# A change to a kernel

A Trainium2 kernel in raw Bass. Each change is traced through the code before it is run; then its result is given, and at the end why.

## The inputs

From the reference program:

~~~python
D_MODEL = 1024
BATCH = 1
SEQ = 512
DEPTH = 2
DEC_BATCH = 8
DEC_SEQ = 16
PAST_LEN = 256
CHUNK = 64
WINDOW = 128
WINDOW_CHUNKS = WINDOW // CHUNK
H_A = 8
KV_A = 2
G_A = H_A // KV_A
HD_A = 64
H_B = 8
Q_LORA = 384
KV_LORA = 256
NOPE_B = 64
ROPE_B = 32
HALF_B = ROPE_B // 2
V_B = 64
ROPE_THETA = 10000.0
N_BUCKETS = 32
MAX_DISTANCE = 128
D_FF = int(math.ceil(8 * D_MODEL / 3 / 256)) * 256
EPS = 1e-6
QBLOCK = 128
NEG = -1e30
SPLITS = [H_A * HD_A, KV_A * HD_A, KV_A * HD_A, Q_LORA, KV_LORA, ROPE_B, D_MODEL, D_MODEL]
D_IN = sum(SPLITS)
SPLIT_IDX = [int(i) for i in np.cumsum(SPLITS)[:-1]]
kernel_name = 'hybrid_swa_sink_mla_streaming_step'
_drawn_inputs = setup_inputs
def setup_inputs(seed: int = 0) -> dict:
    key = jax.random.key(seed)
    ks = jax.random.split(key, 24)
    def nrm(i, shape, scale):
        return jax.random.normal(ks[i], shape, jnp.float32) * scale
    wrows = min(WINDOW, PAST_LEN)
    return {
        'x_prompt': nrm(0, (BATCH, SEQ, D_MODEL), 1.0),
        'x_sample': nrm(1, (DEC_BATCH, DEC_SEQ, D_MODEL), 1.0),
        'cache_a_k': nrm(2, (DEPTH, DEC_BATCH, wrows, KV_A, HD_A), 1.0),
        'cache_a_v': nrm(3, (DEPTH, DEC_BATCH, wrows, KV_A, HD_A), 1.0),
        'cache_b_ckv': nrm(4, (DEPTH, DEC_BATCH, PAST_LEN, KV_LORA), 1.0),
        'cache_b_kpe': nrm(5, (DEPTH, DEC_BATCH, PAST_LEN, ROPE_B), 1.0),
        'rel_table': nrm(6, (N_BUCKETS, H_A), 0.5),
        'g_mix': 1.0 + nrm(7, (DEPTH, D_MODEL), 0.01),
        'w_in': nrm(8, (DEPTH, D_MODEL, D_IN), D_MODEL ** -0.5),
        'sink_a': nrm(9, (DEPTH, H_A), 0.5),
        'g_cq': 1.0 + nrm(10, (DEPTH, Q_LORA), 0.01),
        'w_uq': nrm(11, (DEPTH, Q_LORA, H_B * (NOPE_B + ROPE_B)), Q_LORA ** -0.5),
        'g_ckv': 1.0 + nrm(12, (DEPTH, KV_LORA), 0.01),
        'w_ukv': nrm(13, (DEPTH, KV_LORA, H_B * (NOPE_B + V_B)), KV_LORA ** -0.5),
        'w_oa': nrm(14, (DEPTH, H_A * HD_A, D_MODEL), (H_A * HD_A) ** -0.5),
        'w_ob': nrm(15, (DEPTH, H_B * V_B, D_MODEL), (H_B * V_B) ** -0.5),
        'w_out': nrm(16, (DEPTH, D_MODEL, D_MODEL), D_MODEL ** -0.5),
        'g_ffn': 1.0 + nrm(17, (DEPTH, D_MODEL), 0.01),
        'w_gate': nrm(18, (DEPTH, D_MODEL, D_FF), D_MODEL ** -0.5),
        'w_up': nrm(19, (DEPTH, D_MODEL, D_FF), D_MODEL ** -0.5),
        'w_down': nrm(20, (DEPTH, D_FF, D_MODEL), D_FF ** -0.5),
        'g_final': 1.0 + nrm(21, (D_MODEL,), 0.01),
    }
def setup_inputs(seed=0):
    import zlib
    import numpy as np
    out = dict(_drawn_inputs(seed))
    spreads = {}
    factors = {'g_mix': 5.52,
     'sink_a': 64.0,
     'g_cq': 8.0,
     'g_ckv': 5.74,
     'g_ffn': 5.419,
     'g_final': 30.078}
    for name, (base, spread) in spreads.items():
        noise = np.random.default_rng([zlib.crc32(name.encode()), seed]).standard_normal(out[name].shape)
        drawn = base * np.exp(spread * noise) if base else spread * noise
        out[name] = __import__('jax').numpy.asarray(drawn.astype(out[name].dtype))
    for name, factor in factors.items():
        out[name] = (out[name] * factor).astype(out[name].dtype)
    return out
~~~

## The kernel

This version passes the check below. Parts that the changes do not touch are left out, as marked.

~~~python
import math
from contextlib import ExitStack
import numpy as np
import concourse.bass as bass
from concourse import mybir
F32 = mybir.dt.float32
F32R = mybir.dt.float32r
ALU = mybir.AluOpType
ACT = mybir.ActivationFunctionType
AX = mybir.AxisListType
P = 128
D_MODEL, DEPTH = 1024, 2
# ... lines 13 to 23 left out
KD = D_MODEL // P
KQ, KC = Q_LORA // P, KV_LORA // P
# ... lines 26 to 30 left out
KEYS_A = SEEN + DEC_SEQ
KEYS_B = PAST + DEC_SEQ
REL = 192
FF_PASSES = [5, 4, 4, 4, 5]
FF_LEAD = 4
PAIRS = D_FF // P - FF_LEAD
KH = KD // 2
# ... lines 38 to 47 left out
UNIT_FF = UNIT_OUT + KD
UNIT_DOWN = UNIT_FF + 2 * FF_LEAD
UNITS = UNIT_DOWN + KD * len(FF_PASSES)
TILE_UQ = N_IN
UQ_TILES = 2 + H_B // 2
UQ_AT = [(0, 0), (0, KQ), (1, 0), (1, KQ), (2, 0), (2, KQ)]
TILE_UK = TILE_UQ + UQ_TILES
TILE_UV = TILE_UK + H_B // 2
TILE_MERGE = TILE_UV + N_QT
TILE_OUT = TILE_MERGE + 2 * KD
TILE_FF = TILE_OUT + KD
# ... lines 59 to 65 stand in the diff
RANGES = ((0, CUT), (CUT, T))
POOL_Y = (2, 5)
DVE_Y = ((0, 2), (3, 5), (6, 7), (7, 8))
CREDIT = 2
GROUP_A = 4
GROUPS_SA = DEC_BATCH // GROUP_A
J_A, J_SA, J_B, J_SB = 0, N_CHUNK, N_CHUNK + GROUPS_SA, N_CHUNK + GROUPS_SA + N_QT * H_B
# ... lines 73 to 76 left out
assert UNITS % 2 == 0 and TILES % 2 == 0 and UNIT_MERGE % 2 == 0
# ... lines 78 to 106 left out
    first = sum(FF_PASSES[:p]) - FF_LEAD if p else 0
# ... lines 108 to 153 left out
    def __init__(self, sem, per_layer, first=0):
        self.sem, self.per_layer, self.first, self.n, self.base = sem, per_layer, first, 0, None
# ... lines 156 to 171 left out
def build(nc, io):
    with ExitStack() as ctx:
# ... lines 174 to 182 left out
        def sem(name):
            return ctx.enter_context(nc.semaphore(name))
        xT = keep("xT", [P, KD, T])
        h_off = arena[0]
        h_hi, h_lo = keep("h_hi", [P, KD, T], F32R), keep("h_lo", [P, KD, T], F32R)
        w_raw = keep("w_raw", [P, 2, KD * P])
        w_hi, w_lo = keep("w_hi", [P, 2, KD * P], F32R), keep("w_lo", [P, 2, KD * P], F32R)
        ident, ones = keep("ident", [P, P]), keep("ones", [P, P])
        rope_cos, rope_sin, rope_sign = keep("rope_cos", [P, T]), keep("rope_sin", [P, T]), keep("rope_sign", [P, 1])
        rstd = keep("rstd", [P, T])
# ... lines 193 to 223 left out
        cq_raw = at("cq_raw", [P, KQ, T], F32, A0 + 4 * T * 4)
# ... lines 225 to 294 left out
        def part_source(i, o):
            if o in part_raw:
                return part_raw[o][:, :]
            unit, half = raw_part[o]
# ... lines 299 to 303 left out
        psS = ctx.enter_context(nc.psum_tensor("psS", [P, 2, 512], F32))
# ... lines 305 to 311 left out
        x_loaded = [sem(f"x_loaded{k}") for k in range(KD)]
# ... lines 313 to 317 left out
        w_loaded = [sem("w_loaded0"), sem("w_loaded1")]
        s_w_hi, s_w_lo, w_started = sem("w_hi_made"), sem("w_lo_made"), sem("unit_started")
        acc_full, s_evac = sem("acc_full"), sem("evacuated")
        s_h, s_xsum, s_csum = sem("h_ready"), sem("xsum_ready"), sem("csum_ready")
# ... lines 322 to 344 left out
        front_loaded, s_front_hi, s_front_lo = sem("front_loaded"), sem("front_hi_made"), sem("front_lo_made")
# ... lines 346 to 361 left out
        def window_bank(s, g):
            return psS[:, g, s * 2 * P:(s + 1) * 2 * P]
        def window_out(j):
            return slice(j % 2 * 2 * P, (j % 2 + 1) * 2 * P)
        def sample_cols(i):
            return slice(i * KEYS_A, (i + 1) * KEYS_A)
        def four_samples(t):
            return t[:, 0:GROUP_A * KEYS_A].rearrange("p (b n) -> p b n", b=GROUP_A)
        def score_bank(j):
            return psS[:, j % 2, :] if (j - J_B) % 4 < 2 else acc[:, 1, j % 2, :]
        def turned(j):
            return (pT if j >= J_SB or j % 4 < 2 else pT_far)[:, j % 2, :]
        def acc2(m):
            return acc[:, m % 2, :, 0:HALF]
# ... lines 376 to 379 left out
        def two(ap):
            return ap.rearrange("p (a b) -> p a b", a=2)
        def free3(ap):
            return ap.rearrange("p (a b) -> p a b", b=P)
        def wait_alone(engine, sem_, value):
            engine.wait_ge(sem_, value)
            engine.sem_inc(waits_counted, 1)
        block = ctx.enter_context(nc.Block())
        @block.sync
# ... lines 389 to 398 stand in the diff
                sp.wait_ge(s_w_hi, n - 1)
                sp.wait_ge(s_w_lo, n - 1)
                sp.dma_start(w_raw[:, slot, 0:cols], io["w"][n][:, 0:cols]).then_inc(w_loaded[slot], 16)
            def pair_converted(now, unit):
                sp.wait_ge(s_sum, 4 * now + (4 if unit == 0 else 3))
                sp.wait_ge(s_part_lo, max(OPERAND[now, A11], OPERAND[now, A12]) if unit == 0 else OPERAND[now, A22])
            def load_pair(l, i, unit):
                r = raw_of(i)
                sp.dma_start(raw[r][:, unit, :], io["w_pairs"][l * PAIRS + i][:, unit, :]).then_inc(pair_loaded[r][unit], 16)
            def loads(l, first, count):
                with sp.Fori(0, count // 2) as i:
                    for s in range(2):
                        load(l * UNITS + i * 2 + (first + s), s)
# ... lines 412 to 429 left out
            for l in range(DEPTH):
                for n in range(AHEAD_RAW + (2 if l == 0 else 0), AHEAD_RAW + 4):
                    load(l * UNITS + n, n % 2)
                sp.wait_ge(s_evac, l * TILES + (CREDIT + 1))
# ... lines 434 to 442 left out
                for n in range(N_IN + 2, UNIT_UQ + 3):
# ... lines 444 to 446 left out
                    if n == N_IN + 6:
                        wait_alone(sp, s_kpe, l + 1)
                        sp.wait_ge(s_evac, l * TILES + (CREDIT + N_IN))
# ... lines 450 to 454 left out
                for n in range(UNIT_UQ + 3, UNIT_GB + 2):
# ... lines 456 to 466 left out
                    if n == UNIT_GB:
                        sp.wait_ge(acc_full, l * TILES + TILE_UK)
                        sp.dma_start(kB[NOPE:QK_B, :, :], kpeT[NOPE:QK_B, 0:SEQ].unsqueeze(1).to_broadcast([ROPE, H_B, SEQ])
                                     ).then_inc(s_spread, 16)
                sp.wait_ge(s_evac, l * TILES + (CREDIT + TILE_MERGE))
# ... lines 472 to 516 left out
                for i in range(PAIRS):
                    for u in range(2):
                        if i == 0 or (i > 1 and turn_of(i - 1) is not None):
                            sp.wait_ge(s_w_hi, l * UNITS + (plain - 1 + u))
                            sp.wait_ge(s_w_lo, l * UNITS + (plain - 1 + u))
                        elif i == 1:
                            sp.wait_ge(acc_full, l * TILES + TILE_DOWN)
# ... lines 524 to 533 left out
            for part, (t0, t1) in enumerate(RANGES):
                for n, (a, b) in enumerate(DVE_Y):
                    sp.wait_ge(s_y, len(DVE_Y) * part + n + 1)
                    sp.dma_start(io["yT"][:, a:b, t0:t1], xT[:, a:b, t0:t1]).then_inc(y_out, 16)
# ... lines 538 to 541 left out
        def _(pool):
            pool.memset(eps[:, :], EPS).then_inc(consts_made, 1)
            def lows(first, count):
                with pool.Fori(0, count // 2) as i:
                    for s in range(2):
                        pool.wait_ge(s_w_hi, i * 2 + (first + s + 1))
# ... lines 548 to 550 left out
                        ins.then_inc(s_w_lo, 1)
            def low(n, cols=KD * P, tiles_done=None):
                pool.wait_ge(s_w_hi, n + 1)
                if tiles_done is None:
                    pool.wait_ge(w_started, n)
                else:
                    pool.wait_ge(acc_full, tiles_done)
                for a, b in ((0, cols // 2), (cols // 2, cols)):
                    ins = pool.tensor_tensor(w_lo[:, n % 2, a:b], w_raw[:, n % 2, a:b], w_hi[:, n % 2, a:b], ALU.subtract)
                ins.then_inc(s_w_lo, 1)
            def sums(l, i):
# ... lines 562 to 564 left out
                src = raw[raw_of(i)]
# ... lines 566 to 586 left out
            for part, (t0, t1) in enumerate(RANGES):
                pool.wait_ge(s_xg, KD + part)
                pool.wait_ge(spread_copied, part + 1)
                for k in POOL_Y:
                    pool.tensor_tensor(xT[:, k, t0:t1], xT[:, k, t0:t1], rstd[:, t0:t1], ALU.mult).then_inc(s_y_pool, 1)
        @block.scalar
        def _(act):
            sqr, sqt = Signal(s_sq, 5 + 2 * KD, KD), Signal(s_sqrt, 4)
            def high(l, k, i=None, each=0, cols=KD * P, tiles_done=None):
                slot, pair = k % 2, k // 2
                loaded = l * (16 * UNITS // 2) + 16 * (pair + 1)
                used = l * UNITS + k
                if i is not None:
                    loaded, used = loaded + i * (8 * each), used + i * each
                act.wait_ge(w_loaded[slot], loaded)
                if tiles_done is None:
                    act.wait_ge(w_started, used)
                else:
                    act.wait_ge(acc_full, l * TILES + tiles_done)
                act.activation(w_hi[:, slot, 0:cols], w_raw[:, slot, 0:cols], ACT.Copy).then_inc(s_w_hi, 1)
            made = [0]
            def part_high(l, i, o):
# ... lines 609 to 613 left out
                else:
                    unit = raw_part[o][0]
                    act.wait_ge(pair_loaded[raw_of(i)][unit], 16 * RAW_USE[now])
                if i > 0:
                    act.wait_ge(s_product, PRODUCT[now - 1, o])
                elif o == A11:
                    act.wait_ge(acc_full, l * TILES + TILE_FF)
                else:
                    act.wait_ge(acc_full, l * TILES + TILE_DOWN)
                act.activation(part_hi[o][:, :], part_source(i, o), ACT.Copy).then_inc(s_part_hi, 1)
            def next_high(n, c):
                act.activation(h_hi[:, c, :], xT[:, c, :], ACT.Copy, scale=g_norm[:, n, c:c + 1]).then_inc(s_hhi, 1)
            def p1_copy(l, i):
# ... lines 627 to 630 left out
                act.activation(half_p1[(i + 1) % 2][:, 0:HALF], bank_a[bank_set(i)], ACT.Copy).then_inc(s_p1, 1)
# ... lines 632 to 639 left out
            def act_high(l, i):
                act.wait_ge(s_times, l * PAIRS + i + 1)
                act.activation(two(act_hi[:, act_block(i), :]), halves(0), ACT.Copy).then_inc(s_ahi, 1)
            def norm_high(l, k):
                act.wait_ge(s_norm, (l * KH + k) * 2 + 1)
                act.activation(b11_hi[:, k, :], rows[k % 2][:, 0, :], ACT.Copy).then_inc(s_nhi, 1)
                act.wait_ge(s_norm, (l * KH + k) * 2 + 2)
                act.activation(two(b2_hi[:, k, :]), rows_of(rows, k, 1), ACT.Copy).then_inc(s_nhi, 1)
            def mixed_high(l, k):
                act.wait_ge(s_mixed, (l * KH + k) * 3 + 2)
                act.activation(two(t12_hi[:, k, :]), rows_of(mixed, k, 0), ACT.Copy).then_inc(s_nhi, 1)
                act.wait_ge(s_mixed, (l * KH + k) * 3 + 3)
                act.activation(two(t34_hi[:, k, :]), rows_of(mixed, k, 1), ACT.Copy).then_inc(s_nhi, 1)
            def lead_root(l):
# ... lines 654 to 658 left out
                act.activation(two(rstd[:, :]), psS[:, :, 0:HALF], ACT.Copy).then_inc(s_lead_copied, 1)
                high(l, UNIT_FF + 2)
            def lead_silu(l, t):
                act.wait_ge(s_evac, l * TILES + (CREDIT + TILE_FF + 2 * t + 1))
                act.activation(half_p1[0][:, :], half_p1[0][:, :], ACT.Silu).then_inc(s_silu, 1)
            def lead_high(l, t):
                act.wait_ge(s_evac, l * TILES + (CREDIT + TILE_FF + 2 * t + 2))
                act.activation(act_hi[:, t, :], half_p1[0][:, :], ACT.Copy).then_inc(s_ahi, 1)
# ... lines 667 to 696 left out
            def cycle(l, i):
# ... lines 698 to 702 left out
                if turn is not None:
                    high(l, UNIT_DOWN + KD * turn, cols=FF_PASSES[turn] * P)
                elif not last:
# ... lines 706 to 708 left out
                if turn is not None:
                    high(l, UNIT_DOWN + KD * turn + 1, cols=FF_PASSES[turn] * P, tiles_done=TILE_DOWN + KD * turn)
# ... lines 711 to 714 left out
                if turn is not None:
                    for c in range(2, KD):
                        high(l, UNIT_DOWN + KD * turn + c, cols=FF_PASSES[turn] * P)
                    part_high(l, i + 1, A11)
                if not last:
                    part_high(l, i + 1, S2)
                    part_high(l, i + 1, A12)
                    part_high(l, i + 1, S3)
                else:
                    p = len(FF_PASSES) - 1
                    high(l, UNIT_DOWN + KD * p, cols=FF_PASSES[p] * P)
# ... lines 726 to 760 stand in the diff
            act.wait_ge(consts_made, 2)
            def exps(l, j, parts, width, src, with_sink):
                act.wait_ge(s_maxed, l * JOBS + (j + 1))
                s = j % 2
                for i in range(parts):
                    last = act.activation(width(probs, s, i), src(i), ACT.Exp, bias=nm[:, s, i:i + 1],
                                          accum_out=den[:, s, i:i + 1])
# ... lines 768 to 770 left out
            def turn(l, j, pieces):
                act.wait_ge(s_turned, l * JOBS + (j + 1))
                for rows, cols in pieces:
                    last = act.activation((turned(j) if j >= J_B else pT[:, j % 2, :])[0:rows, cols], psT[0:rows, cols], ACT.Copy)
                last.then_inc(s_pT, 1)
            def out_copy(l, j, dst, src, seen=None):
                act.wait_ge(s_pv, l * JOBS + (j + 1 if seen is None else seen))
                act.activation(dst, src, ACT.Copy).then_inc(s_o, 1)
# ... lines 779 to 837 left out
            def jobs(l, first, last, exp, turn, out, lead):
                exp(l, first)
                for j in range(first, last):
                    if j + 1 < last:
                        exp(l, j + 1)
                    if j == first and lead == GATE_B:
                        high(l, gate_unit(lead) + 1)
# ... lines 845 to 851 left out
                    if gate_started(j) is not None:
                        high(l, gate_unit(gate_started(j)) + 1)
                out(l, last - 1)
                if gate_ended(last - 1) is not None:
                    sigmoid(l, gate_ended(last - 1))
            for l in range(DEPTH):
                sqr.layer(l)
                sqt.layer(l)
# ... lines 860 to 870 stand in the diff
                        sqr.fire(act.activation(sum_c[:, :], cq_raw[:, 0, :], ACT.Square))
                    elif m in (2, 3):
                        if m == 2:
                            act.wait_ge(s_cq_scaled, l * 2 + 2)
                        else:
                            act.wait_ge(s_evac, l * TILES + (CREDIT + m))
                        sqr.fire(act.activation(sq[:, (m - 1) % 2, :], cq_raw[:, m - 1, :], ACT.Square))
                    elif m == 4:
                        act.wait_ge(stat_done, l * 4 + 2)
                    if m in (4, 5):
                        act.wait_ge(s_evac, l * TILES + (CREDIT + m))
                        sqr.fire(act.activation(sum_c[:, :] if m == 4 else sq[:, 1, :], ckvT[:, m - 4, :], ACT.Square))
                    if m == 6:
                        root(l, 2, psU, rstd_c, KV_LORA)
                    if 2 < m < N_IN - 1:
                        high(l, m + AHEAD_HI)
                    if m == 4:
                        root(l, 1, psS, rstd_q, Q_LORA)
                for r in range(4):
                    act.wait_ge(s_vprep, l * 4 + (r + 1))
                    if r < 2:
                        act.activation(vwin[:, 4 * r:4 * r + 4, :], free3(bank[r]), ACT.Copy).then_inc(s_vprep_c, 1)
                    else:
                        act.activation(va_c[SEEN:KEYS_A, 4 * (r - 2):4 * (r - 1), :], free3(bank[r])[0:DEC_SEQ],
                                       ACT.Copy).then_inc(s_vprep_c, 1)
# ... lines 896 to 898 left out
                for t, (u, block_) in enumerate(UQ_AT):
                    if block_ == 0:
                        high(l, UNIT_UQ + u + 1)
                    if t >= 2:
                        act.wait_ge(acc_full, l * TILES + (TILE_UQ + t + 1))
# ... lines 904 to 906 left out
                for c in range(H_B // 2):
                    act.wait_ge(acc_full, l * TILES + (TILE_UK + c + 1))
                    act.activation(kB[0:NOPE, 2 * c + 1, :], acc[NOPE:P, c % 2, 0, :], ACT.Copy).then_inc(s_kcopy, 1)
# ... lines 910 to 912 left out
                for r in range(8):
# ... lines 914 to 922 left out
                    else:
                        if r == 4:
                            act.wait_ge(s_cvn_zero, l + 1)
                        act.activation(cvn[0:DEC_SEQ, 2 * (r - 4):2 * (r - 3), :],
                                       bank[r - 4][0:DEC_SEQ].rearrange("p (b n) -> p b n", b=2), ACT.Copy).then_inc(s_sprep_c, 1)
                jobs(l, J_SB, JOBS, exp_b, turn_b, out_b, GATE_SB)
                act.wait_ge(s_obs, l + 1)
                act.activation(obT[:, :, SEQ:T], free3(psS[:, 0, :]), ACT.Copy).then_inc(s_obs_c, 1)
                act.wait_ge(s_obs_c, l + 1)
                for k in range(8):
                    act.activation(o_hi[:, k, :], o_all[:, k, :], ACT.Copy).then_inc(s_ohi, 1)
# ... lines 934 to 940 left out
                for c in range(KD):
                    high(l, UNIT_OUT + c + AHEAD_HI)
                    act.wait_ge(s_evac, l * TILES + (CREDIT + TILE_OUT + c + 1))
                    if c >= 3:
                        act.wait_ge(s_h, l * 2 * KD + (KD + c - 1))
# ... lines 946 to 952 left out
                unit, tile = UNIT_DOWN + KD * p, TILE_DOWN + KD * p
                if True:
                    if l == DEPTH - 1:
# ... lines 956 to 958 left out
                        for c in range(KD):
                            if c < KD - 2:
                                high(l, unit + c + 2, cols=n_k * P)
                            for n, (t0, t1) in enumerate([(0, T)] if c < KD - 1 else [(0, CUT), (CUT, T)]):
                                if c < KD - 1:
                                    act.wait_ge(s_evac, l * TILES + (CREDIT + tile + c + 1))
# ... lines 965 to 973 left out
                    else:
                        for c in range(KD):
                            high(l, unit + c + 2, cols=(n if c < KD - 2 else KD) * P)
                            act.wait_ge(s_evac, l * TILES + (CREDIT + tile + c + 1))
                            if c >= 3:
                                act.wait_ge(s_h, l * 2 * KD + (2 * KD + c - 1))
# ... lines 980 to 984 left out
            def token_root(part):
                t0, t1 = RANGES[part]
                act.wait_ge(s_tokens, part + 1)
                act.activation(rstd5[:, t0 // P:t1 // P], psU[:, 1 - part, t0 // P:t1 // P], ACT.Sqrt, bias=eps[:, 0:1],
                               scale=1.0 / D_MODEL).then_inc(s_tok_root, 1)
                act.activation(xT[:, KD - 1, t0:t1], xT[:, KD - 1, t0:t1], ACT.Copy,
                               scale=g_norm[:, 2 * DEPTH, KD - 1:KD]).then_inc(s_xg, 1)
            def copy_spread(part):
                t0, t1 = RANGES[part]
                act.wait_ge(s_spread_again, part + 1)
                act.activation(rstd[:, t0:t1], acc[:, 0, part, 0:t1 - t0], ACT.Copy).then_inc(spread_copied, 1)
# ... lines 996 to 999 left out
            for part, (t0, t1) in enumerate(RANGES):
                for n, k in enumerate(POOL_Y):
                    act.wait_ge(s_y_pool, len(POOL_Y) * part + n + 1)
                    act.dma_start(io["yT"][:, k, t0:t1], xT[:, k, t0:t1]).then_inc(y_out, 16)
        @block.tensor
        def _(pe):
            def unit_ready(n):
                pe.wait_ge(s_w_lo, n + 1)
            def tile_free(m):
                pe.wait_ge(s_evac, m + 1)
# ... lines 1010 to 1014 left out
            def bias_table():
                pe.wait_ge(table_loaded, 32)
                pe.matmul(psU[0:8, 0, 0:REL], table[:, :], onehot[:, :], start=True, stop=True).then_inc(rel_done, 1)
# ... lines 1018 to 1081 left out
            def score_b(l, j):
                if j == J_B + 2:
                    pe.wait_ge(s_evac, l * TILES + (CREDIT + TILE_MERGE))
# ... lines 1085 to 1221 left out
            def pair(l, i, unit, tile_, hi, lo, n_k, last_wait=None):
# ... lines 1223 to 1229 left out
            def token_sums(src, first, last_, start, stop, half=1):
                for j in range(first, last_):
                    out = pe.matmul(psU[:, half, j:j + 1], src[:, j * P:(j + 1) * P], ones[:, 0:1], start=start and j == first,
                                    stop=stop, skip_group_check=True)
                return out
            def first_pair(l, unit, tile_, h_seen, sums):
                for s in range(2):
                    unit_ready(l * UNITS + (unit + s))
                    tile_free(l * TILES + (tile_ + s))
                    for k in range(KD):
# ... lines 1240 to 1242 left out
                        if s == 0 and k == KD - 1:
                            pe.wait_ge(s_lead_diag, l + 1)
                            for half in range(2):
                                last = pe.matmul(psS[:, half, 0:HALF], ones[:, :], lead_diag[:, half * HALF:(half + 1) * HALF],
                                                 start=True, stop=True)
                            last.then_inc(s_lead_spread, 1)
                        if s == 0:
                            pe.wait_ge(s_h, h_seen + (k + 1))
                        for w, x, s0, s1 in ((w_hi, h_hi, k == 0, False), (w_hi, h_lo, False, False), (w_lo, h_hi, False, k == KD - 1)):
                            for half in range(2):
                                last = pe.matmul(acc[:, s, half, 0:HALF], w[:, s, k * P:(k + 1) * P],
                                                 x[:, k, half * HALF:(half + 1) * HALF], start=s0, stop=s1)
                                if s0 and half == 0:
# ... lines 1256 to 1279 stand in the diff
                        if s0 and half == 0:
                            last.then_inc(w_started, 1)
# ... lines 1282 to 1295 stand in the diff
            def sum_of_cq(l):
                pe.wait_ge(s_csum, l * 2 + 1)
                pe.wait_ge(s_sqrt, l * 4 + 1)
                reduce_sum(sum_c, psS)
            def sum_of_ckv(l):
                pe.wait_ge(s_csum, l * 2 + 2)
                pe.wait_ge(rel_copied, 1)
                reduce_sum(sum_c, psU)
            def in_tile(l, m, between=None):
                unit_ready(l * UNITS + m)
                tile_free(l * TILES + m)
                passes(m, m % 2, [(k, h_hi[:, k, :], h_lo[:, k, :]) for k in range(KD)], True, None,
                       None if between is None else lambda: between(l))
            def passes(m, slot, blocks, starts, last_wait=None, between=None):
                for a, (bi, xh, xl) in enumerate(blocks):
# ... lines 1311 to 1315 left out
                    whi, wlo = w_hi[:, slot, bi * P:(bi + 1) * P], w_lo[:, slot, bi * P:(bi + 1) * P]
# ... lines 1317 to 1323 left out
                last.then_inc(acc_full, 1)
            def down(l, p):
                unit, tile_ = UNIT_DOWN + KD * p, TILE_DOWN + KD * p
# ... lines 1327 to 1334 left out
            def two_tiles(l, unit, tile_, n_k, seen, early):
                for s, blocks in ((0, range(n_k - 1)), (1, range(early)), (0, range(n_k - 1, n_k)), (1, range(early, n_k))):
# ... lines 1337 to 1350 left out
                    if blocks[-1] == n_k - 1:
                        last.then_inc(acc_full, 1)
            products = [0]
            def product(l, i, o):
# ... lines 1355 to 1358 left out
                out, xh, xl, cols, fresh = {
# ... lines 1360 to 1363 left out
                if o == A11 and i == 0:
                    pe.wait_ge(s_evac, l * TILES + (CREDIT + TILE_DOWN - 1))
# ... lines 1366 to 1368 left out
                elif o == A11 and now >= 2:
                    pe.wait_ge(s_silu_a, now - 1)
                    pe.wait_ge(s_last_two, now - 1)
                    if y == 0:
                        pe.wait_ge(s_evac, l * TILES + (CREDIT + TILE_DOWN + KD * sum(1 for j in range(i) if turn_of(j) is not None)))
                elif o == S1 and i == 0:
                    pe.wait_ge(s_evac, l * TILES + (CREDIT + TILE_DOWN))
# ... lines 1376 to 1379 left out
                elif o == A22:
                    pe.wait_ge(s_u3, now + 1)
                elif o == S4:
                    pe.wait_ge(s_c22, now + 1)
                pe.wait_ge(s_part_lo, OPERAND[now, o])
                for k in range(KH):
                    whi, wlo = part_hi[o][:, k * P:(k + 1) * P], part_lo[o][:, k * P:(k + 1) * P]
                    for w, x, s0, s1 in ((whi, xh, k == 0, False), (whi, xl, False, False), (wlo, xh, False, k == KH - 1)):
                        last = pe.matmul(out, w, x[:, k, cols], start=fresh and s0, stop=s1, skip_group_check=True)
                last.then_inc(s_product, 1)
            def last_tiles(l, unit, tile_, n_k):
                u, m = l * UNITS + unit, l * TILES + tile_
                unit_ready(u)
                tile_free(m)
                passes(tile_, unit % 2, [(k, act_hi[:, k, :], act_lo[:, k, :]) for k in range(n_k)], True)
                unit_ready(u + 1)
                tile_free(m + 1)
                s = (unit + 1) % 2
                for part, (t0, t1) in enumerate([(0, CUT), (CUT, T)]):
                    for k in range(n_k):
                        whi, wlo = w_hi[:, s, k * P:(k + 1) * P], w_lo[:, s, k * P:(k + 1) * P]
                        for w, x, s0, s1 in ((whi, act_hi, k == 0, False), (whi, act_lo, False, False),
                                             (wlo, act_hi, False, k == n_k - 1)):
                            last = pe.matmul(acc[:, (tile_ + 1) % 2, part, 0:t1 - t0], w, x[:, k, t0:t1], start=s0, stop=s1)
                    last.then_inc(s_part, 1)
# ... lines 1405 to 1411 stand in the diff
                in_tile(l, 6, sum_of_ckv)
                in_tile(l, 7)
                with pe.Fori(0, 2) as i:
                    pair(l, i, 8, 8, h_hi, h_lo, KD)
                pe.wait_ge(s_evac, T0 + (CREDIT + KQ + KC + 3))
                pe.wait_ge(s_sqrt, l * 4 + 3)
# ... lines 1418 to 1428 left out
                pe.wait_ge(s_evac, T0 + (CREDIT + N_IN))
# ... lines 1430 to 1447 left out
                for c in range(H_B // 2):
# ... lines 1449 to 1461 left out
                    last.then_inc(acc_full, 1)
                unit_ready(l * UNITS + (UNIT_UKV + 1))
                for t in range(N_QT):
# ... lines 1465 to 1475 left out
                    last.then_inc(acc_full, 1)
# ... lines 1477 to 1559 left out
        def _(dve):
# ... lines 1561 to 1589 left out
            def fill(l, m):
                dve.wait_ge(acc_full, l * TILES + (m + 1))
            def split(src, hi, lo, s):
                then(chain, dve.tensor_copy(hi, src))
                then(s, dve.tensor_tensor(lo, src, hi, ALU.subtract))
            dve.memset(ones[:, :], 1.0).then_inc(consts_made, 1)
            dve.wait_ge(consts_made, 2)
            for n in range(CREDIT):
                dve.memset(nm[:, 0, n:n + 1], 0.0).then_inc(s_evac, 1)
# ... lines 1599 to 1629 stand in the diff
            assert count == PROLOGUE_CHAIN
            chain.first = count
            dve.wait_ge(const_loaded, 16 * 8)
            def invert(l, k, t, alone=False):
                dve.wait_ge(s_sqrt, l * 4 + (k + 1))
                then(chain, dve.reciprocal(t[:, :], t[:, :]), alone)
            def add_square(l, k, i, total, s):
# ... lines 1637 to 1640 left out
            def window_step(l, a, b):
                if a is not None:
                    s, lo = a % 2, CHUNK if a == 0 else 0
                    dve.wait_ge(s_scored, l * JOBS + (a // 2 * 2 + 2 if a < J_SA else a + 1))
                    if a < J_SA:
                        n, v, sink = 4, free3(probs[:, s, :])[:, :, lo:], sink_p[:, l, :]
                        for g in range(KV_A):
                            q = slice(2 * g, 2 * g + 2)
# ... lines 1649 to 1669 left out
                if b is not None:
# ... lines 1671 to 1673 left out
                    cols = P - lo if b < J_SA else KEYS_A
# ... lines 1675 to 1732 left out
            def part_low(l, i, o):
# ... lines 1734 to 1736 left out
                dve.tensor_tensor(part_lo[o][:, :], part_source(i, o), part_hi[o][:, :], ALU.subtract).then_inc(s_part_lo, 1)
# ... lines 1738 to 1757 left out
            def last_two(l, i):
# ... lines 1759 to 1762 left out
                dve.tensor_tensor(four[:, 1:3, :], banks_bd[bank_set(i)], two(half_p1[(i + 1) % 2][:, :]), ALU.add).then_inc(s_last_two, 1)
# ... lines 1764 to 1782 left out
            def mix_rows(l, k):
                n, src, dst = (l * KH + k) * 3, rows[k % 2], mixed[k % 2]
# ... lines 1785 to 1787 left out
                dve.tensor_tensor(dst[:, :, :].rearrange("p (a b) t -> p b a t", b=2)[:, 0],
                                  src[:, :, :].rearrange("p (a b) t -> p b a t", b=2)[:, 1], src[:, 0:2, :], ALU.subtract).then_inc(s_mixed, 1)
                dve.wait_ge(s_mixed, n + 1)
                dve.tensor_tensor(dst[:, 1, :], src[:, 3, :], dst[:, 0, :], ALU.subtract).then_inc(s_mixed, 1)
                dve.wait_ge(s_mixed, n + 2)
                dve.tensor_tensor(dst[:, 3, :], src[:, 2, :], dst[:, 1, :], ALU.subtract).then_inc(s_mixed, 1)
            def norm_low(l, k):
                dve.wait_ge(s_nhi, nhi_count(l, k, 1))
                dve.tensor_tensor(b11_lo[:, k, :], rows[k % 2][:, 0, :], b11_hi[:, k, :], ALU.subtract).then_inc(s_nlo, 1)
                dve.wait_ge(s_nhi, nhi_count(l, k, 2))
                dve.tensor_tensor(two(b2_lo[:, k, :]), rows_of(rows, k, 1), two(b2_hi[:, k, :]), ALU.subtract).then_inc(s_nlo, 1)
            def mixed_low(l, k):
                dve.wait_ge(s_mixed, (l * KH + k) * 3 + 3)
                dve.wait_ge(s_nhi, nhi_count(l, k, 3))
                dve.tensor_tensor(two(t12_lo[:, k, :]), rows_of(mixed, k, 0), two(t12_hi[:, k, :]), ALU.subtract).then_inc(s_nlo, 1)
                dve.wait_ge(s_nhi, nhi_count(l, k, 4))
                dve.tensor_tensor(two(t34_lo[:, k, :]), rows_of(mixed, k, 1), two(t34_hi[:, k, :]), ALU.subtract).then_inc(s_nlo, 1)
# ... lines 1805 to 1810 left out
            def lead_weight(l, n):
                unit, slot = l * UNITS + UNIT_FF + n, (UNIT_FF + n) % 2
                dve.wait_ge(s_w_hi, unit + 1)
                dve.wait_ge(w_started, unit)
                dve.tensor_tensor(w_lo[:, slot, :], w_raw[:, slot, :], w_hi[:, slot, :], ALU.subtract).then_inc(s_w_lo, 1)
# ... lines 1816 to 1922 left out
            for l in range(DEPTH):
# ... lines 1924 to 1927 left out
                for j in range(2):
                    dve.wait_ge(s_evac, l * TILES + (CREDIT + j + 1))
# ... lines 1930 to 2018 left out
                with dve.Fori(0, KD // 2) as i:
# ... lines 2020 to 2022 left out
                    for cc in range(2):
                        pair = tmp[2 * cc:2 * cc + 2]
                        dve.wait_ge(gates_in[cc], l * (16 * KD) + i * 32 + 32)
                        for q in range(2):
                            dve.wait_ge(acc_full, l * TILES + i * 4 + (TILE_MERGE + 2 * cc + q + 1))
# ... lines 2028 to 2053 left out
                tile_, unit = TILE_DOWN + KD * p, UNIT_DOWN + KD * p
# ... lines 2055 to 2103 left out
def _weight_units(w_in, w_uq, w_ukv, w_oa, w_ob, w_out, w_gate, w_up, w_down):
# ... lines 2105 to 2108 left out
    for l in range(DEPTH):
        n = l * UNITS
        wi = w_in[l].reshape(KD, P, -1)
        cols = [cut[3] + P * j + np.arange(P) for j in range(KQ)] + [cut[4] + P * j + np.arange(P) for j in range(KC)]
# ... lines 2113 to 2129 left out
        for (u, first), w in zip(UQ_AT, tiles):
# ... lines 2131 to 2158 left out
        for count in FF_PASSES:
# ... lines 2160 to 2209 left out
    io = {k: nc.dram_tensor(f"in_{k}", v.shape, F32, kind="ExternalInput").ap() for k, v in arrays.items()}
# ... lines 2211 to 2233 left out
~~~

## The check

Each version is built for the chip and then run in the instruction-level simulator with its race detector on. The run must end, and the outputs must be finite and agree with the reference within bounds. A version can fail by a data race, a semaphore race, a deadlock, NaN or inf, wrong values, a read of memory that it has not written, or a refusal by the build. The simulator fills memory that was never written with NaN and refuses most reads of bytes that still belong to an earlier tile.

## Change 1, to the kernel above

~~~diff
--- before.py
+++ after.py
@@ -59,7 +59,6 @@
 TILE_DOWN = TILE_FF + 2 * FF_LEAD
 TILES = TILE_DOWN + KD * len(FF_PASSES)
 AHEAD_RAW, AHEAD_HI = 4, 2
-LEAD = 5
 FRONT = KD // 2 * P
 WARM_UP = 11
 CUT = 3 * P
@@ -389,10 +388,11 @@
         def _(sp):
             sp.dma_start(w_raw[:, 0, 0:FRONT], io["w"][0][:, 0:FRONT]).then_inc(front_loaded, 16)
             sp.dma_start(g_norm[:, :, :], io["g_norm"]).then_inc(g_loaded, 16)
+            sp.dma_start(xT[:, 1, :], io["xT"][:, 1, :]).then_inc(x_loaded[1], 16)
             sp.dma_start(w_raw[:, 0, FRONT:KD * P], io["w"][0][:, FRONT:KD * P]).then_inc(w_loaded[0], 16)
+            for k in (4, 6, 7):
+                sp.dma_start(xT[:, k, :], io["xT"][:, k, :]).then_inc(x_loaded[k], 16)
             sp.dma_start(w_raw[:, 1, :], io["w"][1]).then_inc(w_loaded[1], 16)
-            for k in range(KD // 2, KD):
-                sp.dma_start(xT[:, k, :], io["xT"][:, k, :]).then_inc(x_loaded[k], 16)
             sp.dma_start(table[:, :], io["rel_table"]).then_inc(table_loaded, 16)
             sp.dma_start(onehot[:, :], io["onehot"]).then_inc(table_loaded, 16)
             def load(n, slot, cols=KD * P):
@@ -726,35 +726,44 @@
                     high(l, UNIT_DOWN + KD * p + 1, cols=FF_PASSES[p] * P, tiles_done=TILE_DOWN + KD * p)
                     silu_second(l, i)
                     act_high(l, i)
-            def root(l, k, src, dst, n, unit=None):
+            def root_table(l, k):
                 if l * 4 + k > 0:
                     act.wait_ge(s_warm, l * 4 + k)
                 act.activation(warm[:, :], eps[:, :], ACT.Sqrt).then_inc(s_warm, 1)
+            def raw_tile(l, j):
+                act.wait_ge(acc_full, l * TILES + (j + 1))
+                act.activation(two(cq_raw[:, j, :]), acc2(j), ACT.Copy).then_inc(s_evac, 1)
+            def root(l, k, src, dst, n, unit=None):
+                root_table(l, k)
                 if unit is not None:
                     high(l, unit)
+                root_of(l, k, src, dst, n)
+            def root_of(l, k, src, dst, n):
                 act.wait_ge(stat_done, l * 4 + (k + 1))
                 sqt.fire(act.activation(two(dst[:, :]), src[:, :, 0:HALF], ACT.Sqrt, bias=eps[:, 0:1], scale=1.0 / n))
-            for k in range(KD // 2):
+            for k in (0, 2, 3, 5):
                 act.dma_start(xT[:, k, :], io["xT"][:, k, :]).then_inc(x_loaded[k], 16)
-            def first_hi(n):
-                act.wait_ge(w_loaded[n], 16)
-                act.activation(w_hi[:, n, :], w_raw[:, n, :], ACT.Copy).then_inc(s_w_hi, 1)
+            def first_hi(n, front):
+                cols = slice(0, FRONT) if front else slice(FRONT, KD * P)
+                act.activation(w_hi[:, n, cols], w_raw[:, n, cols], ACT.Copy).then_inc(s_front_hi if front else s_w_hi, 1)
             def first_square(k):
                 act.activation(sq_all[:, k, :], xT[:, k, :], ACT.Square).then_inc(s_sq, 1)
             act.wait_ge(front_loaded, 16)
-            act.activation(w_hi[:, 0, 0:FRONT], w_raw[:, 0, 0:FRONT], ACT.Copy).then_inc(s_front_hi, 1)
+            first_hi(0, True)
             act.wait_ge(g_loaded, 16)
             for k in range(KD):
                 if k == KD // 2 - 1:
                     act.wait_ge(w_loaded[0], 16)
-                    act.activation(w_hi[:, 0, FRONT:KD * P], w_raw[:, 0, FRONT:KD * P], ACT.Copy).then_inc(s_w_hi, 1)
-                if k == LEAD:
-                    first_hi(1)
+                    first_hi(0, False)
                 act.wait_ge(x_loaded[k], 16)
                 act.activation(h_hi[:, k, :], xT[:, k, :], ACT.Copy, scale=g_norm[:, 0, k:k + 1]).then_inc(s_hhi, 1)
-                if k >= 4:
-                    first_square(k - 4)
-            for k in range(KD - 4, KD):
+            act.wait_ge(w_loaded[1], 16)
+            first_hi(1, True)
+            first_hi(1, False)
+            for k in range(KD):
+                if k == 2:
+                    act.wait_ge(acc_full, 1)
+                    high(0, AHEAD_HI)
                 first_square(k)
             act.wait_ge(rel_done, 1)
             act.activation(rel_row[:, :], psU[0:8, 0, 0:REL], ACT.Copy).then_inc(rel_copied, 1)
@@ -860,11 +869,17 @@
                 for m in range(N_IN):
                     if m == 0:
                         act.wait_ge(acc_full, l * TILES + 1)
-                        high(l, AHEAD_HI)
-                        for j in range(2):
-                            act.wait_ge(acc_full, l * TILES + (j + 1))
-                            act.activation(two(cq_raw[:, j, :]), acc2(j), ACT.Copy).then_inc(s_evac, 1)
-                        root(l, 0, psS, rstd, D_MODEL, 1 + AHEAD_HI)
+                        if l > 0:
+                            high(l, AHEAD_HI)
+                        act.activation(two(cq_raw[:, 0, :]), acc2(0), ACT.Copy).then_inc(s_evac, 1)
+                        if l > 0:
+                            raw_tile(l, 1)
+                            root(l, 0, psS, rstd, D_MODEL, 1 + AHEAD_HI)
+                        else:
+                            root_table(l, 0)
+                            high(l, 1 + AHEAD_HI)
+                            raw_tile(l, 1)
+                            root_of(l, 0, psS, rstd, D_MODEL)
                         high(l, 2 + AHEAD_HI)
                     elif m == 1:
                         act.wait_ge(s_cq_scaled, l * 2 + 1)
@@ -1256,24 +1271,24 @@
                                     last.then_inc(w_started, 1)
                     last.then_inc(acc_full, 1)
             def lead_block(l, s, k, h_seen):
-                first = l == 0 and s == 0
+                if l > 0:
+                    if k == 0:
+                        unit_ready(l * UNITS + s)
+                    if s == 0:
+                        pe.wait_ge(s_h, h_seen + (k + 1))
+                elif k == 0:
+                    pe.wait_ge(s_front_hi, s + 1)
+                elif k == KD // 2:
+                    unit_ready(s)
                 if k == 0:
-                    if not first:
-                        unit_ready(l * UNITS + s)
                     tile_free(l * TILES + s)
-                if first and k == 0:
-                    pe.wait_ge(s_front_hi, 1)
-                if first and k == KD // 2:
-                    unit_ready(0)
-                if first:
+                if l == 0 and s == 0:
                     pe.wait_ge(s_hhi, k + 1)
-                elif s == 0:
-                    pe.wait_ge(s_h, h_seen + (k + 1))
                 for w, x, s0, s1 in ((w_hi, h_hi, k == 0, False), (w_hi, h_lo, False, False), (w_lo, h_hi, False, k == KD - 1)):
-                    if first and x is h_lo:
+                    if l == 0 and s == 0 and x is h_lo:
                         pe.wait_ge(s_h, k + 1)
-                    if first and w is w_lo and k == 0:
-                        pe.wait_ge(s_front_lo, 1)
+                    if l == 0 and k == 0 and w is w_lo:
+                        pe.wait_ge(s_front_lo, s + 1)
                     for half in range(2):
                         last = pe.matmul(acc[:, s, half, 0:HALF], w[:, s, k * P:(k + 1) * P],
                                          x[:, k, half * HALF:(half + 1) * HALF], start=s0, stop=s1)
@@ -1282,14 +1297,11 @@
                 if k == KD - 1:
                     last.then_inc(acc_full, 1)
             def lead_pair(l, h_seen):
-                lag = LEAD if l == 0 else KD
-                for k in range(KD + lag):
-                    if l == 0 and k == KD - 1:
-                        bias_table()
-                    if k >= lag:
-                        lead_block(l, 1, k - lag, h_seen)
-                    if k < KD:
-                        lead_block(l, 0, k, h_seen)
+                for s in range(2):
+                    for k in range(KD):
+                        if l == 0 and s == 1 and k == KD - 1:
+                            bias_table()
+                        lead_block(l, s, k, h_seen)
             def sum_of_x(l):
                 pe.wait_ge(s_xsum, l * 2 + 1)
                 reduce_sum(sum_x, psS)
@@ -1405,7 +1417,9 @@
             for l in range(DEPTH):
                 T0 = l * TILES
                 lead_pair(l, l * 2 * KD)
-                in_tile(l, 2, sum_of_x)
+                if l == 0:
+                    sum_of_x(l)
+                in_tile(l, 2, sum_of_x if l > 0 else None)
                 in_tile(l, 3)
                 in_tile(l, 4, sum_of_cq)
                 in_tile(l, 5)
@@ -1599,31 +1613,27 @@
                 dve.wait_ge(s_evac, n + 1)
             dve.wait_ge(g_loaded, 16)
             count = 0
-            def first_lo(n):
-                dve.wait_ge(s_w_hi, n + 1)
-                dve.tensor_tensor(w_lo[:, n, :], w_raw[:, n, :], w_hi[:, n, :], ALU.subtract).then_inc(s_w_lo, 1)
+            def first_lo(n, front):
+                dve.wait_ge(s_front_hi if front else s_w_hi, n + 1)
+                cols = slice(0, FRONT) if front else slice(FRONT, KD * P)
+                dve.tensor_tensor(w_lo[:, n, cols], w_raw[:, n, cols], w_hi[:, n, cols],
+                                  ALU.subtract).then_inc(s_front_lo if front else s_w_lo, 1)
             def first_add(k):
                 dve.wait_ge(s_sq, k + 1)
                 if k > 1:
                     dve.wait_ge(dve_chain, k - 1)
                 a = dve.tensor_tensor(sum_x[:, :], sq_all[:, 0, :] if k == 1 else sum_x[:, :], sq_all[:, k, :], ALU.add)
                 a.then_inc(s_xsum if k == KD - 1 else dve_chain, 1)
-            dve.wait_ge(s_front_hi, 1)
-            dve.tensor_tensor(w_lo[:, 0, 0:FRONT], w_raw[:, 0, 0:FRONT], w_hi[:, 0, 0:FRONT], ALU.subtract).then_inc(s_front_lo, 1)
+            first_lo(0, True)
             for k in range(KD):
                 if k == KD // 2 - 1:
-                    dve.wait_ge(s_w_hi, 1)
-                    dve.tensor_tensor(w_lo[:, 0, FRONT:KD * P], w_raw[:, 0, FRONT:KD * P], w_hi[:, 0, FRONT:KD * P],
-                                      ALU.subtract).then_inc(s_w_lo, 1)
-                if k == LEAD:
-                    first_lo(1)
+                    first_lo(0, False)
                 dve.wait_ge(s_hhi, k + 1)
                 dve.scalar_tensor_tensor(h_lo[:, k, :], xT[:, k, :], g_norm[:, 0, k:k + 1], h_hi[:, k, :],
                                          ALU.mult, ALU.subtract).then_inc(s_h, 1)
-                if k >= 6:
-                    first_add(k - 5)
-                    count += 1
-            for k in range(3, KD):
+            first_lo(1, True)
+            first_lo(1, False)
+            for k in range(1, KD):
                 first_add(k)
                 count += k < KD - 1
             dve.wait_ge(s_h, KD)
~~~

### Trace

1. The hunks in order.
 - `LEAD` is removed.
 - SP queue: xT blocks 1, 4, 6, 7 are loaded among the first weight loads, each with its own `x_loaded[k]`.
 - ACT: `root` is split into `root_table` and `root_of`, and `raw_tile` is new. The ACT queue loads xT 0, 2, 3, 5. `first_hi` works in halves, with unit 1's front on `s_front_hi`. Squares follow, and `high(0, 2)` now sits before square 2.
 - ACT, layer loop m == 0: for l == 0, tile 0 is evacuated first, then table, `high(0,3)`, tile 1 and root.
 - PE: `lead_block` uses `s_front_hi`/`s_front_lo` for both units. `lead_pair` runs tile 0 and then tile 1. `sum_of_x` comes before tile 2 in layer 0.
 - DVE: `first_lo` works in halves, unit 1 comes after all `h_lo`, and the adds come last.

2. Names and loads. The printed uses of `LEAD` all go (ACT loop, PE lag, DVE loop). xT: SP has {1,4,6,7} and ACT has {0,2,3,5}, so all eight blocks are loaded once. ACT waits `x_loaded[k]` at 16 before each use, and DVE reads xT behind `s_hhi`. Closed.

3. Do the halves cover unit 1? FRONT = 4*128 = 512. `first_hi(1, True)` writes columns 0:512 with `s_front_hi` 2, and `first_hi(1, False)` writes 512:1024 with `s_w_hi` 2. ACT waits `w_loaded[1]` 16 first. PE tile 1 waits `s_front_hi` 2 at k = 0, `s_front_lo` 2 before the first `w_lo`, and `unit_ready(1)`, that is `s_w_lo >= 2`, at k = 4. Blocks 0 to 3 read columns below 512. Coverage is right as long as each count means what it says.

4. Is there a cycle in layer 0? ACT does squares 0 and 1, then `acc_full` 1, then `high(0,2)` with `w_loaded[0]` 32 and `w_started` 2. Tile 0 needs `s_evac` 1, front and rest of unit 0, and `s_h` 1 to 8, and none of these depends on the squares. Tile 1's first matmul needs `s_front_hi` 2 and `s_evac` 2 (the CREDIT memsets), and gives `w_started` 2. The load of unit 2 needs `s_w_hi` 1 and `s_w_lo` 1. All are reachable, and ACT continues to the squares.

5. Next, `rel_done` comes from `bias_table` at s = 1, k = 7. ACT evacuates tile 0 (`s_evac` 3). PE runs `sum_of_x` after `s_xsum` 1, whose eight squares are already issued. Then tile 2 needs `s_evac` 3 and unit 2. It gives `w_started` 3, which frees `high(0,3)`, and `raw_tile(0,1)` raises `s_evac` to 4 for tile 3. `root_of` has its `stat_done`. No cycle appears.

6. DVE chain count. Before: two adds counted in the first loop, plus k = 3 to 6, makes 6. Now k = 1 to 6 makes 6. `first_add(k)` waits `dve_chain` k-1, and the last add goes to `s_xsum`. The prologue count agrees.

7. Is w_hi slot 0 safe under `high(0,2)`? `acc_full` 1 shows that tile 0 is finished. The DVE reads of w_hi slot 0 ended before `s_w_lo` 1, which PE waited for at tile 0's k = 4. Closed by that wait. For w_hi slot 1, `high(0,3)` waits `w_started` 3. Tile 2 starts after tile 1, which needed `s_w_lo` 2, so the same suspicion moves on to that count.

8. Who can raise `s_w_lo` to 2? DVE raises it in `first_lo(0, False)` and `first_lo(1, False)`. Pool raises it for later units: `lows` has `pool.wait_ge(s_w_hi, i * 2 + (first + s + 1))` and ends `ins.then_inc(s_w_lo, 1)`. Its middle lines are left out, but the printed sibling `low` waits `s_w_hi` n+1 and `w_started` n. For unit 2 these are `s_w_hi` 3 and `w_started` 2. The question is whether they still imply DVE's second increment.

9. The old chain. `w_started` 2 came from the first matmul of unit 1, behind `unit_ready(1)`, hence `s_w_lo >= 2`. At that time only DVE could have supplied both counts. Pool's increment for unit 2 was therefore ordered after DVE's two. The general rule held too, for n of 2 or more: a started unit n-1 implied n low halves.

10. The new chain. The first matmul of unit 1 has k = 0, s0 true and w = `w_hi`. Before it PE passes `s_front_hi` 2 and `tile_free(1)`, plus tile 0's waits (`s_w_lo` 1, `s_front_lo` 1, `s_h` 8). It fires `w_started` 2 before the `s_front_lo` 2 wait. Nothing there follows `first_lo(1, True)` or `first_lo(1, False)`, which DVE issues after its eighth `h_lo`.

11. Does another edge close it? ACT's `high(0,2)` is behind `acc_full` 1, `w_started` 2 and `w_loaded[0]` 32. The load behind the last waits only `s_w_hi` 1 and `s_w_lo` 1 (`n - 1` with n = 2). ACT takes no later wait on DVE before firing `s_w_hi` 3. Squares 0 and 1 have no wait. So Pool may subtract unit 2 and raise `s_w_lo` while DVE's second half of unit 1 is pending. The Trainium skill's overview says that the engines run in parallel and synchronize only through semaphores, so DVE's being usually earlier gives no order.

12. Consequence. With `s_w_lo` at 1 from DVE, Pool's unit 2 increment can make it 2. PE's `unit_ready(1)` at k = 4 then passes before w_lo slot 1 columns 512:1024 exist. SP's load of unit 3 waits `s_w_hi` 2 and `s_w_lo` 2 too, and could overwrite w_raw slot 1 under DVE's read. In a typical timing DVE's two subtractions finish well before Pool has unit 2, so values would be right, yet the wait of 2 can be met by different increments.

13. Remaining places. In layer 1 `lead_block` keeps `unit_ready` at k = 0 and `s_h` for s = 0, and `raw_tile(1,1)` precedes the root as before. `s_front_lo` and `s_front_hi` each have one incrementing engine. `bias_table` writes psU and `sum_of_x` writes psS, in PE order. These close.

14. Forecast: no deadlock and no wrong value on an ordinary schedule. The fault met first is the unordered pair of increments on `s_w_lo`, from DVE for unit 1 and Pool for unit 2, against the waits for 2. The remaining doubt is the left-out middle of `lows`, which could hold another wait. The data races in step 12 follow from the semaphore race.

Verdict before the run: it fails with a semaphore race (chance of passing: 21 in 100).

### Result

The version failed with a semaphore race.

~~~text
SemaphoreRace: Pool (I-1337) increments semaphore 119:w_lo_made from 2 to 3 and is not ordered after SP (I-179)'s wait for it >= 2, which can be met by DVE (I-15421) (incremented it to 2) and also by this update: on hardware the wait may pass after either.
~~~

## Trying a fix

Steps 8 to 12 found this fault. The message's SP wait is the unit 3 load's `s_w_lo >= 2`; DVE's increment is `first_lo(1, False)`, and Pool's 2 to 3 is unit 2's. A repair must order Pool after DVE: ACT can supply that before `s_w_hi` 3, leaving PE's early start alone.

~~~diff
--- before.py
+++ after.py
@@ -764,4 +764,5 @@
                 if k == 2:
                     act.wait_ge(acc_full, 1)
+                    act.wait_ge(s_w_lo, 2)
                     high(0, AHEAD_HI)
                 first_square(k)
~~~

Only DVE can meet ACT's new wait, because Pool needs `s_w_hi` 3, which ACT fires afterwards. Pool's increment therefore follows both DVE increments that the SP and PE waits count. No cycle arises: DVE needs only `s_hhi`, `s_front_hi` 2 and `s_w_hi` 2 to finish unit 1, all fired earlier by ACT. No semaphore total changes. The remaining risk is a fault hidden behind this one, likely in left-out buffer placement around the moved squares or earlier evacuation. Chance of passing: 85 in 100.

The patched version passed the check.

The run confirms that DVE's second low half, awaited by ACT before `s_w_hi` 3, clears the message and brings no deadlock; the patched version was not run on a chip. It cures the fault, but ACT's squares 2 to 7 now wait for that half. A Pool wait for `s_w_lo` 2 after `pool.memset(eps[:, :], EPS)` should serve too. The forecast's "DVE needs only" leaves out `dve.wait_ge(g_loaded, 16)`, raised by SP's load, and `dve.wait_ge(consts_made, 2)`, which also needs Pool's `memset` of `eps`.

## Why change 1 failed

The rule behind the message: an update that is ordered neither after a wait nor after the increments which that wait counted may meet it instead. Before the change `unit_ready(l * UNITS + s)` stood at k = 0 of unit 1, so the start signal of that unit proved `s_w_lo >= 2`, that is, `w_lo` made for units 0 and 1. A chip is exposed too, since the skill's architecture overview has the engines synchronize only through semaphores. If DVE is late, PE could read unwritten `w_lo` columns 512:1024, and SP could overwrite `w_raw` slot 1 while DVE reads it (not run).

The trace in hindsight. The forecast was right, by the right cause. Steps 10 and 11 decided it, and both hold; step 12 named the SP load whose wait the message reports. Step 8 inferred the waits of `lows` and its part in unit 2 from the sibling `low`, as the middle lines and the calls of `lows` are left out, and the fix's argument that Pool first needs `s_w_hi` 3 rests on the same reading; the result settles step 14's doubt about a further wait there. The patched version also orders the two data hazards of step 12, the overwrite of `w_raw` slot 1 and the early read of `w_lo`, through the same added wait.

To carry over. When a wait on a counting semaphore is moved behind an instruction that gives a start signal, check what that signal still proves to engines that raise the same counting semaphore. Here `w_started` 2 had silently carried `s_w_lo >= 2`.
